# A change to a kernel

A Trainium2 kernel in raw Bass. Each change is traced through the code before it is run; then its result is given, and at the end why.

## The inputs

From the reference program:

~~~python
D_MODEL = 1024
BATCH = 1
SEQ = 1024
DEPTH = 2
DEC_BATCH = 1
DEC_SEQ = 32
PAST_LEN = 1024
CHUNK = 64
N_MEM = 256
NORM_EPS = 1e-6
NEG_INF = -1e30
N_EVEN = (DEPTH + 1) // 2
N_ODD = DEPTH // 2
GLA_HEADS = 4
GLA_DK = 64
GLA_DV = 128
GLA_QK = GLA_HEADS * GLA_DK
GLA_V = GLA_HEADS * GLA_DV
GLA_LR = 16
GLA_TAU = 16.0
SWA_HEADS = 8
SWA_KV_HEADS = 2
SWA_GROUP = SWA_HEADS // SWA_KV_HEADS
SWA_HD = 64
WINDOW = 128
WIN_CHUNKS = WINDOW // CHUNK
N_BUCKETS = 32
MAX_DIST = 128
AB_SIZES = (GLA_QK, GLA_QK, GLA_V, GLA_V, GLA_LR, SWA_HEADS * SWA_HD, SWA_KV_HEADS * SWA_HD, SWA_KV_HEADS * SWA_HD)
AB_SPLIT = tuple(int(s) for s in np.cumsum(AB_SIZES)[:-1])
AB_IN = int(sum(AB_SIZES))
AB_OUT = GLA_V + SWA_HEADS * SWA_HD
RW_HD = 64
RW_HEADS = D_MODEL // RW_HD
RW_DECAY_LORA = 64
RW_A_LORA = 64
RW_G_LORA = 128
RW_LN_EPS = 64e-5
X_HEADS = 4
X_HD = D_MODEL // X_HEADS
D_FF = ((8 * D_MODEL + 3 * 256 - 1) // (3 * 256)) * 256
f32 = jnp.float32
~~~

The reference program's inputs, by name, type and shape:

~~~text
x_prompt: float32 [1, 1024, 1024]
x_sample: float32 [1, 32, 1024]
cache_swa_k: float32 [1, 1, 128, 2, 64]
cache_swa_v: float32 [1, 1, 128, 2, 64]
state_gla: float32 [1, 1, 4, 64, 128]
state_rwkv: float32 [1, 1, 16, 64, 64]
state_shift: float32 [1, 1, 1024]
cache_mem_k: float32 [2, 1, 256, 4, 256]
cache_mem_v: float32 [2, 1, 256, 4, 256]
mem_prompt: float32 [1, 256, 1024]
rel_bias: float32 [32, 8]
norm_mix: float32 [2, 1024]
norm_xattn: float32 [2, 1024]
norm_ffn: float32 [2, 1024]
norm_mem: float32 [2, 1024]
norm_final: float32 [1024]
ab_w_in: float32 [1, 1024, 2320]
gla_w_a2: float32 [1, 16, 256]
gla_b_a: float32 [1, 256]
gla_onorm: float32 [1, 128]
swa_sink: float32 [1, 8]
ab_w_out: float32 [1, 1024, 1024]
rw_mu: float32 [1, 6, 1024]
rw_wr: float32 [1, 1024, 1024]
rw_wk: float32 [1, 1024, 1024]
rw_wv: float32 [1, 1024, 1024]
rw_wo: float32 [1, 1024, 1024]
rw_w0: float32 [1, 1024]
rw_w1: float32 [1, 1024, 64]
rw_w2: float32 [1, 64, 1024]
rw_a0: float32 [1, 1024]
rw_a1: float32 [1, 1024, 64]
rw_a2: float32 [1, 64, 1024]
rw_g1: float32 [1, 1024, 128]
rw_g2: float32 [1, 128, 1024]
rw_kk: float32 [1, 1024]
rw_ka: float32 [1, 1024]
rw_rk: float32 [1, 16, 64]
rw_lnx_w: float32 [1, 1024]
rw_lnx_b: float32 [1, 1024]
xa_wq: float32 [2, 1024, 1024]
xa_wk: float32 [2, 1024, 1024]
xa_wv: float32 [2, 1024, 1024]
xa_wo: float32 [2, 1024, 1024]
ffn_w1: float32 [2, 1024, 2816]
ffn_w3: float32 [2, 1024, 2816]
ffn_w2: float32 [2, 2816, 1024]
~~~

## The kernel

This version passes the check below. Parts that the changes do not touch are left out, as marked.

~~~python
from contextlib import ExitStack, contextmanager
import numpy as np
import concourse.bass as bass
from concourse import mybir
F32 = mybir.dt.float32
F32R = mybir.dt.float32r
ALU = mybir.AluOpType
ACT = mybir.ActivationFunctionType
AX = mybir.AxisListType
ds = bass.ds
P = 128
D = 1024
# ... lines 13 to 18 left out
C = 32
NCH = TOK // C
# ... lines 21 to 24 left out
HD = 64
# ... lines 26 to 30 left out
PAIRS = RH // 2
# ... lines 32 to 54 left out
def three_passes(nc, outs, lhs, rhs, start, stop):
    (lh, ll), (rh, rl) = lhs, rhs
# ... lines 57 to 63 left out
def gla(nc, ps, a, o, ab, gate, y, x, ones, ident):
    PB = BLK // C
    with ExitStack() as ctx:
        sb = lambda s, *shape: ctx.enter_context(nc.sbuf_tensor(f"gl_{s}", [P, *shape], F32))
        sem = lambda s: ctx.enter_context(semaphore(nc, f"gl_{s}"))
# ... lines 69 to 72 left out
        mask, keep, gain, eps, one = sb("mask", P), sb("keep", BLK), sb("gain", 1), sb("eps", 1), sb("one", 1)
        sq, rsg = sb("sq", GLA_HEADS, BLK), sb("rs", GLA_HEADS, BLK)
        z_in, qk_in, v_in, g_in = ([sem(f"{s}_in{i}") for i in range(2)] for s in ("z", "qk", "v", "g"))
        mask_in, keep_in, gain_in, init_in, set_, cleared = (
            sem(s) for s in ("mask_in", "keep_in", "gain_in", "init_in", "set", "cleared"))
# ... lines 78 to 83 left out
        A, G, S, Y, TOTAL = 0, 2, 3, 5, 7
        block = ctx.enter_context(nc.Block())
        two = lambda d, r, b: d[r:r + 2 * P, columns(b)].rearrange("(a p) t -> p a t", p=P)
        four = lambda r, b: ab[r:r + 4 * P, columns(b)].rearrange("(h p) t -> p h t", p=P)
        halves = (slice(0, HD), slice(HD, P))
        old, new = (lambda c: 2 if c == NPC else c % 2), (lambda c: 3 if c == NPC else (c + 1) % 2)
        by_chunk = lambda t: t.rearrange("r p (c t) -> r p c t", t=C)
        chunks = lambda b: slice(b * PB, (b + 1) * PB)
# ... lines 92 to 135 left out
        def _(pool):
# ... lines 137 to 139 left out
            for tile in (kp, qp):
                nc.gpsimd.memset(tile[:], 0.0).then_inc(cleared, 1)
            for b in range(BLOCKS):
                s = b % 2
                pool.wait_ge(v_in[s], 16 * (b // 2 + 1))
                if b == 0:
                    pool.wait_ge(cleared, 2)
# ... lines 147 to 159 left out
        def _(pe):
# ... lines 161 to 175 left out
            def scan(c):
# ... lines 177 to 180 left out
                for p, r in enumerate(halves):
                    mm = nc.tensor.matmul(ps[:, S + p, 0:GLA_DV], kv[r, s, 0, :], kv[r, s, 1, :], start=True, stop=True)
# ... lines 183 to 217 left out
        def _(dve):
# ... lines 219 to 228 left out
            def queries(b):
# ... lines 230 to 232 left out
                if b == 0:
                    dve.wait_ge(cleared, 2)
# ... lines 235 to 240 left out
            def add(c):
# ... lines 242 to 245 left out
                nc.vector.tensor_tensor(state[:, new(c)], ps[:, S:S + 2, 0:GLA_DV], state[:, old(c)], ALU.add).then_inc(s_added, 1)
# ... lines 247 to 298 left out
                    act.wait_ge(dec_set, b - 1)
                nc.scalar.activation(t[:, s], zz[:, s], ACT.Abs).then_inc(act_step, 1)
                act.wait_ge(act_step, 3 * b + 1)
                nc.scalar.activation(l[:, s], t[:, s], ACT.Exp, scale=-1.0).then_inc(act_step, 1)
                act.wait_ge(act_step, 3 * b + 2)
                if b == 0:
                    act.wait_ge(set_, 2)
                nc.scalar.activation(t[:, s], l[:, s], ACT.Ln, bias=one[:]).then_inc(act_step, 1)
            def grow(b):
                s = b % 2
                act.wait_ge(cums, 2 * b + 2)
                nc.scalar.activation(t[:, s], c_[:, s], ACT.Exp, scale=1.0 / GLA_TAU).then_inc(grown, 1)
                nc.scalar.activation(l[:, s], c_[:, s], ACT.Exp, scale=-1.0 / GLA_TAU).then_inc(grown, 1)
            def kv_(c):
                act.wait_ge(turned, c + 1)
                nc.scalar.activation(kv[:, c % 2], ps[:, A + c % 2, 0:2 * P].rearrange("r (n x) -> r n x", n=2), ACT.Copy)\
                    .then_inc(kv_out, 1)
            def leave(c):
                act.wait_ge(y_done, c + 1)
                nc.scalar.activation(y[:, :, c * C:(c + 1) * C].rearrange("r (p h) t -> r p h t", h=2),
                                     ps[:, Y, 0:P].rearrange("r (p h t) -> r p h t", p=2, h=2), ACT.Copy,
                                     scale=GLA_DK ** -0.5).then_inc(y_out, 1)
            def square(b, h0, h1):
                act.wait_ge(y_out, min(NCH, PB * (b + 1)))
                if b:
                    act.wait_ge(sums, GLA_HEADS * b)
                nc.scalar.activation(sq[:, h0:h1], y[:, h0:h1, columns(b)], ACT.Square).then_inc(squares, 1)
            def log(b, h, bank):
                act.wait_ge(sums, GLA_HEADS * b + h + 1)
                if b:
                    act.wait_ge(normed, b)
                nc.scalar.activation(rsg[:, h], ps[:, bank, 0:BLK], ACT.Ln, bias=eps[:], scale=1.0 / P).then_inc(logs, 1)
            def scale(b, h0, h1):
                act.wait_ge(logs, GLA_HEADS * b + h1)
                nc.scalar.activation(rsg[:, h0:h1], rsg[:, h0:h1], ACT.Exp, scale=-0.5).then_inc(scales, 1)
            def silu(b):
                act.wait_ge(g_in[b % 2], 16 * (b // 2 + 1))
                nc.scalar.activation(sg[:, b % 2], sg[:, b % 2], ACT.Silu).then_inc(gated, 1)
            soft(0)
            grow(0)
            kv_(0)
            for c in range(NCH):
                if c + 1 < NCH:
                    kv_(c + 1)
                leave(c)
                b, r = c // PB, c % PB
                if b and r == 0:
                    square(b - 1, 0, GLA_HEADS)
                if b and 1 <= r <= GLA_HEADS:
                    log(b - 1, r - 1, TOTAL)
                if b + 1 < BLOCKS:
                    if r == 1:
                        soft(b + 1)
                    if r == 5:
                        grow(b + 1)
                if b and r == 6:
                    scale(b - 1, 0, GLA_HEADS)
                if b and r == 7:
                    silu(b - 1)
                if b == BLOCKS - 1 and r == 9:
                    silu(b)
                    nc.scalar.preload_act_table_set(LN_EXP)
            b = BLOCKS - 1
            square(b, 0, 1)
            square(b, 1, 2)
            for h in range(GLA_HEADS):
                log(b, h, h)
                scale(b, h, h + 1)
                if h + 2 < GLA_HEADS:
                    square(b, h + 2, h + 3)
def delta_scan(nc, ps, a, ra_d, g_d, kbt_d, vt_d, tt_d, dec, y, p_out, s_out, x, x_d, ln, ident):
    N, SLOTS = NPC + 1, 3
    with ExitStack() as ctx:
        sb = lambda s, *shape: ctx.enter_context(nc.sbuf_tensor(f"ds_{s}", [P, *shape], F32))
        sem = lambda s: ctx.enter_context(semaphore(nc, f"ds_{s}"))
        state = sb("state", 2, PAIRS, HD)
        turned = ctx.enter_context(nc.sbuf_tensor("ds_turned", [HD, 2, PAIRS, P], F32))
        of_head = sb("of_head", 2)
        g_in, ra_in, kbt, v = (sb(s, SLOTS, PAIRS, 2, HD) for s in ("g_in", "ra_in", "kbt", "v"))
        tt = sb("tt", SLOTS, 2, PAIRS // 2, 2, HD)
# ... lines 379 to 385 stand in the diff
            sem(s) for s in ("s_done", "s_added", "state_ready", "y_done", "y_out"))
        end_turned, end_out, stored, x_in, ln_in = (sem(s) for s in ("end_turned", "end_out", "stored", "x_in", "ln_in"))
        ROWS, REST, OPENS = 2, 3, 4
        block = ctx.enter_context(nc.Block())
        chunk = lambda n: NPC if n == 0 else n - 1
        which = lambda n: 1 if n == 0 else 0
        two = lambda n: (0, 0) if n == 0 else (1 + (n - 1) // 2, (n - 1) % 2)
        last = lambda l: 2 * l
        chunks = lambda l: (2 * (l - 1), 2) if l else (NPC, 1)
        LOADS = NPC // 2 + 1
        loads = lambda l: l // SLOTS + 1
        tt_due = lambda l: 16 * (8 * loads(l) - (4 if l % SLOTS == 0 else 0))
# ... lines 398 to 403 stand in the diff
            sp.dma_start(by_pair(turned[:, 0]), a["state_rwkv"][0, 0].rearrange("h i j -> i h j")).then_inc(init_in, 16)
            for l in range(LOADS):
                if l >= SLOTS:
                    sp.wait_ge(y_done, last(l - SLOTS) + 1)
                c, w = chunks(l)
                for t, d in ((g_in, g_d), (ra_in, ra_d)):
                    sp.dma_start(t[:, l % SLOTS, :, 0:w, :], d[:, :, c:c + w, :].rearrange("p r c x -> r p c x"))\
                        .then_inc(rows_in[l % SLOTS], 16)
                if l >= SLOTS:
# ... lines 413 to 418 stand in the diff
                        .then_inc(rest_in[l % SLOTS], 16)
                if l == SLOTS:
                    sp.dma_start(x[:], x_d.rearrange("(k p) t -> p k t", p=P)).then_inc(x_in, 16)
                if 6 <= l < 14:
                    j, s, h = (l - 6) // 4, (l - 6) // 2 % 2, l % 2
                    sp.dma_start(ln[s * HD:(s + 1) * HD, j, h::2], (a["rw_lnx_w"][0], a["rw_lnx_b"][0])[j]
                                 .rearrange("(q s h d) -> s h d q", s=2, h=2, d=HD)[s, h]).then_inc(ln_in, 16)
            sp.wait_ge(end_out, 2)
            for n, dst in enumerate((p_out, s_out)):
                sp.dma_start(dst.rearrange("h i j -> i h j"), by_pair(turned[:, n])).then_inc(stored, 16)
            sp.wait_ge(stored, 32)
            sp.wait_ge(x_in, 16)
            sp.wait_ge(ln_in, 128)
        @block.gpsimd
        def _(pool):
# ... lines 434 to 439 stand in the diff
                    for h in range(2):
                        r = odd * HD + h * C
                        for sub in range(w):
                            pool.dma_start(tt[r:r + C, s, sub, :, h, C:HD], tt_d[odd, h, :, :, c + sub, :]).then_inc(got, 16)
        @block.tensor
        def _(pe):
            pe.wait_ge(init_in, 16)
            for p in range(PAIRS):
                mm = nc.tensor.transpose(ps[:, 7, p * HD:(p + 1) * HD], turned[:, 0, p, :], ident[0:HD, 0:HD])
            mm.then_inc(init_turned, 1)
            side = (slice(0, HD), slice(HD, P))
            def z_part(q, lhs, rhs, start):
                for p in range(4 * q, 4 * q + 4):
                    at = p // 2 % 2 * HD
# ... lines 454 to 461 stand in the diff
                                          skip_group_check=True)
                return mm
# ... lines 464 to 471 stand in the diff
                    pe.wait_ge(z_out, 2 * n)
                for q in range(2):
                    z_part(q, lambda p: g[:, s, p, 0], lambda p: v[:, l % SLOTS, p, sub, :], True)
                for q in range(2):
                    if n < 2:
                        pe.wait_ge(init_set, 2)
                    else:
                        pe.wait_ge(state_ready, 2 * (n - 1) + q + 1)
# ... lines 480 to 488 stand in the diff
                    for p in range(4 * q, 4 * q + 4):
                        r, at = side[p % 2], p // 2 % 2 * HD
                        mm = nc.tensor.matmul(ps[:, 2 + 2 * q + p % 2, at:at + HD],
# ... lines 492 to 497 stand in the diff
                        for h in range(2):
                            r, at = side[h], p % 4 * HD
                            mm = nc.tensor.matmul(ps[r, 2 + 2 * q, at:at + HD], kbt[r, l % SLOTS, p, sub, :], vu[r, p, :],
                                                  start=True, stop=True)
                    mm.then_inc(s_done, 1)
                y_part(n, lambda p: vu[:, p, :], lambda p: g[:, s, p, 1], False).then_inc(y_done, 1)
            pe.wait_ge(state_ready, 2 * N)
            for n in range(2):
                for p in range(PAIRS):
                    mm = nc.tensor.transpose(ps[0:HD, 2 * n + p // 4, p % 4 * P:p % 4 * P + P], state[:, n, p, :], ident[:])
# ... lines 508 to 523 stand in the diff
            for n in range(N):
                l, sub = two(n)
                S = state[:, which(n)]
                for q in range(2):
                    dve.wait_ge(z_done, 2 * n + q + 1)
                    nc.vector.tensor_copy(z[:, 2 * q:2 * q + 2, :], bank(q, 2)).then_inc(z_out, 1)
                dve.wait_ge(rest_in[l % SLOTS], 16 * REST * loads(l))
                for q in range(2):
                    dve.wait_ge(u_done, 2 * n + q + 1)
                    by_side = lambda t: half(t, q).rearrange("r (a e) i -> r e a i", e=2)
                    u = ps[:, 2 + 2 * q:4 + 2 * q, 0:2 * HD].rearrange("p e (a i) -> p e a i", i=HD)
                    nc.vector.tensor_tensor(by_side(vu), u, by_side(v[:, l % SLOTS, :, sub, :]), ALU.add)\
                        .then_inc(u_out, 1)
                for q in range(2):
                    dve.wait_ge(s_done, 2 * n + q + 1)
                    nc.vector.tensor_tensor(half(S, q), bank(2 + 2 * q), half(S, q), ALU.add).then_inc(s_added, 1)
                    dve.wait_ge(s_added, 2 * n + q + 1)
                    decay = dec[:, 4 * q:4 * q + 4, chunk(n):chunk(n) + 1].broadcast_to([P, 4, HD])
                    nc.vector.tensor_tensor(half(S, q), half(S, q), decay, ALU.mult).then_inc(state_ready, 1)
            for n in range(2):
                dve.wait_ge(end_turned, n + 1)
                nc.vector.tensor_copy(turned[:, n].rearrange("i (q a) j -> i q (a j)", q=2), ps[0:HD, 2 * n:2 * n + 2, :])\
                    .then_inc(end_out, 1)
        @block.scalar
        def _(act):
            act.wait_ge(heads_in, 16)
            def open_out(n):
                l, sub = two(n)
                act.wait_ge(rows_in[l % SLOTS], 16 * ROWS * loads(l))
                if n >= 2:
                    act.wait_ge(y_done, n - 1)
                for t, src in ((g, g_in), (ra, ra_in)):
                    for h in range(2):
                        nc.scalar.activation(t[:, n % 2, :, :, h], src[:, l % SLOTS, :, sub, :]
                                             .rearrange("r p (a t) -> r p a t", a=2), ACT.Copy, scale=of_head[:, h:h + 1])\
                            .then_inc(opened, 1)
            def empty(n):
                act.wait_ge(y_done, n + 1)
                nc.scalar.activation(y[:, :, chunk(n) * C:(chunk(n) + 1) * C],
                                     ps[:, 6 + n % 2, 0:4 * HD].rearrange("p (a t) -> p a t", a=PAIRS), ACT.Copy)\
                    .then_inc(y_out, 1)
            open_out(0)
            for n in range(N):
                if n + 1 < N:
                    open_out(n + 1)
                empty(n)
def front(nc, ps, a, o, x, h, rs, ident, ones):
    W, MT = 2 * P, NM // P
    with ExitStack() as ctx:
        sb = lambda s, *shape: ctx.enter_context(nc.sbuf_tensor(f"fr_{s}", [P, *shape], F32))
        half = lambda s, *shape: ctx.enter_context(nc.sbuf_tensor(f"fr_{s}", [P, *shape], F32R))
        sem = lambda s: ctx.enter_context(semaphore(nc, f"fr_{s}"))
        t, w, out = sb("t", 2, D), sb("w", 2, KT, W), sb("out", 2, MT, W)
        wh, wl = half("wh", 2, KT, W), half("wl", 2, KT, W)
        mh, ml = half("mh", 2, KT, NM), half("ml", 2, KT, NM)
        m = x[:, :, SEQ - NM:SEQ]
        acc, sq, g, eps, col = sb("acc", TOK), sb("sq", 2, BLK), sb("g", 3, KT), sb("eps", 1), sb("col", 2 * MT)
        ident_in, ones_set, eps_set, gain_in = sem("ident_in"), sem("ones_set"), sem("eps_set"), sem("gain_in")
        tile_in, w_in, stored = ([sem(f"{n}{s}") for s in range(2)] for n in ("tile_in", "w_in", "stored"))
        turned, copied, highs, lows, products, emptied = (
            sem(s) for s in ("turned", "copied", "highs", "lows", "products", "emptied"))
        m_squares, m_summed, m_sums, m_logs, m_scales, m_highs, m_lows = (
            sem(s) for s in ("m_squares", "m_summed", "m_sums", "m_logs", "m_scales", "m_highs", "m_lows"))
        squares, added, sums, logs, scales, x_highs, x_lows = (
            sem(s) for s in ("squares", "added", "sums", "logs", "scales", "x_highs", "x_lows"))
        block = ctx.enter_context(nc.Block())
        units = [(l, a[f"xa_w{kv}"][l], o[f"p_mem_{kv}"][l, 0].rearrange("n h d -> n (h d)"), q * W)
                 for l in range(2) for kv in "kv" for q in range(D // W)]
        N = len(units)
        tiles = [(P, a["mem_prompt"][0, i * P:(i + 1) * P, :], m, i * P) for i in range(MT)]
        tiles += [(P, a["x_prompt"][0, i * P:(i + 1) * P, :], x[:], i * P) for i in range(SEQ // P)]
        tiles += [(DEC, a["x_sample"][0], x[:], SEQ)]
        START, PER = (4, 7, 10), 4
        normed = lambda u: [KT * b + PER * (u - START[b]) + i for b in range(BLOCKS) for i in range(PER)
                            if 0 <= u - START[b] < KT // PER]
        tiles_for = (3, 6, 9)
        @block.sync
        def _(sp):
            def load_tile(j):
                tok, src, _, _ = tiles[j]
# ... lines 604 to 788 left out
        self.due, seen = [], [0, 0]
# ... lines 790 to 813 left out
def columns(b):
    return slice(b * BLK, (b + 1) * BLK)
# ... lines 816 to 828 left out
        at, before = self.place(j, b)
# ... lines 830 to 857 left out
        at, before = self.place(j, b)
# ... lines 859 to 861 left out
class Rms:
    def __init__(self, nc, ctx, name, x, rs, ones, acc=None, sq=None):
        self.nc, self.x, self.rs, self.ones = nc, x, rs, ones
        sb = lambda s, *shape: ctx.enter_context(nc.sbuf_tensor(f"{name}_{s}", [P, *shape], F32))
        sem = lambda s: ctx.enter_context(semaphore(nc, f"{name}_{s}"))
# ... lines 867 to 905 left out
class Norm(Rms):
    def __init__(self, nc, ctx, name, x, parts, gain, rs, ones, acc=None, sq=None):
# ... lines 908 to 910 left out
        self.gain_in, self.highs, self.lows = (ctx.enter_context(semaphore(nc, f"{name}_{s}"))
# ... lines 912 to 934 left out
def after_mixer(nc, ps, a, o, x, l, ys, mix, wo, rs, ident, ones, ahead=(), ending=None):
# ... lines 936 to 941 left out
    with ExitStack() as ctx:
# ... lines 943 to 970 left out
        after = Rms(nc, ctx, f"am{l}_after", x, rs, ones, norm.acc, norm.sq)
        gate = norm.sq
        sem = lambda s: ctx.enter_context(semaphore(nc, f"am{l}_{s}"))
# ... lines 974 to 1193 left out
        def _(dve):
# ... lines 1195 to 1217 left out
            def leave(n):
# ... lines 1219 to 1221 left out
                tiles, at = slice(2 * h, 2 * h + 2), slice(t0, t0 + m)
# ... lines 1223 to 1324 left out
def low_ranks(nc, ps, a, o, x, rs, x_d, cols, weights, parts, into, mix_d, pairones):
# ... lines 1326 to 1329 left out
    with ExitStack() as ctx:
        sb = lambda s, *shape: ctx.enter_context(nc.sbuf_tensor(f"lr_{s}", [P, *shape], F32))
        sem = lambda s: ctx.enter_context(semaphore(nc, f"lr_{s}"))
# ... lines 1333 to 1337 left out
        SLOTS = 5
# ... lines 1339 to 1351 left out
        count, before = [0] * SLOTS, []
# ... lines 1353 to 1355 left out
        def scale(ops, w, back, name, lo, hi):
            by = (un if back == 0 else mu)[:, MU[name]].rearrange("p (k o) -> p k o", o=1).broadcast_to([P, KT, hi - lo])
            return ops.tensor_tensor(w[:, back, :, lo:hi], w[:, 1, :, lo:hi], by, ALU.mult)
# ... lines 1359 to 1393 left out
        def _(pe):
# ... lines 1395 to 1407 left out
            def look_wa(b):
# ... lines 1409 to 1411 left out
                for half in range(2):
                    r = slice(HD * half, HD * half + HD)
# ... lines 1414 to 1438 left out
        def _(act):
# ... lines 1440 to 1460 left out
            def bend(n, mid, rows_, func):
                act.wait_ge(lowered, n + 1)
                b, r = n % BLOCKS, slice(*rows_)
# ... lines 1464 to 1512 left out
        def _(dve):
# ... lines 1514 to 1534 left out
            def rest(n):
                b, k = n // KT % BLOCKS, n % KT
                dve.wait_ge(highs, n + 1)
                cols = slice(b * BLK, b * BLK + wide(b))
# ... lines 1539 to 1559 left out
        def _(pool):
# ... lines 1561 to 1563 left out
            for n, (w, there, name, lo, hi) in enumerate(((wa, 2, "w", 0, HD), (wg, 1, "g", 0, P))):
                pool.wait_ge(wa_in if w is wa else wg_in, 16 * there)
                scale(nc.gpsimd, w, 0, name, lo, hi).then_inc(mixed_w, 1)
                pool.wait_ge(mixed_w, n + 1)
                scale(nc.gpsimd, w, 1, name, lo, hi).then_inc(scaled_g if w is wg else scaled, 1)
# ... lines 1569 to 1578 left out
def tables(nc, ps, a, x, rs, groups, parts, w_d, a_d, r_d, mix_d, beta_d, ra_d, g_d, kbt_d, vt_d, lt_d, tt_d, bonus_d, dec, ident,
# ... lines 1580 to 1582 left out
    with ExitStack() as ctx:
        sb = lambda s, *shape: ctx.enter_context(nc.sbuf_tensor(f"tb_{s}", [P, *shape], F32))
        sem = lambda s: ctx.enter_context(semaphore(nc, f"tb_{s}"))
# ... lines 1586 to 1589 left out
        V, A = sb("v", 2, TOK), sb("a", 2, TOK)
# ... lines 1591 to 1593 left out
        ra, kb, gs, kbt = rk[:, 0], rk[:, 1], gk[:, 0], gk[:, 1]
# ... lines 1595 to 1641 left out
        def tile_low(eng, ops, n):
            b, k = n // KT % BLOCKS, n % KT
            eng.wait_ge(part_highs, n + 1)
            at = slice(b * BLK, b * BLK + wide(b))
            ops.tensor_tensor(parts[1][:, k, at], ms[:, n % RING, 0:wide(b)], whole(parts[0][:, k, at]), ALU.subtract)\
# ... lines 1647 to 1684 left out
        def substitute(eng, ops, n, lo, hi, q, i):
# ... lines 1686 to 1688 left out
            r, w, m = i + 1, C - 1 - i, hi - lo
            t = inv_t[:, lo:hi, 0:r * w].rearrange("l a (r w) -> l a r w", r=r)
            if q or i:
                eng.wait_ge(added[n], (C - 1) * q + i)
            ops.tensor_tensor(t, inv_x[q][:, lo:hi, 0:r, i:i + 1].broadcast_to([lanes, m, r, w]),
                              inv_m[q][:, lo:hi, i:i + 1, i + 1:C].broadcast_to([lanes, m, r, w]), ALU.mult)\
                .then_inc(outer[n], 1)
            eng.wait_ge(outer[n], (C - 1) * q + i + 1)
            block_ = inv_x[q][:, lo:hi, 0:r, i + 1:C]
            ops.tensor_tensor(block_, block_, t, ALU.add).then_inc(added[n], 1)
        @block.sync
        def _(sp):
# ... lines 1701 to 1724 left out
            for s in range(STEPS):
# ... lines 1726 to 1739 left out
                if prepares(s):
# ... lines 1741 to 1750 left out
                    sp.dma_start(ra_d[p + 1], ra[:]).then_inc(ra_stored, 16)
# ... lines 1752 to 1775 left out
        def _(pe):
# ... lines 1777 to 1789 left out
            def cross(p, i):
# ... lines 1791 to 1796 left out
                for k in range(c0, c1):
                    for r in (slice(0, HD), slice(HD, P)):
# ... lines 1799 to 1806 left out
                for k in range(c0, c1):
                    for r in (slice(0, HD), slice(HD, P)):
                        mm = nc.tensor.matmul(ps[r, 7, (k - c0) * HD:(k - c0 + 1) * HD], kb[r, k, :], ra[r, k, :],
                                              start=True, stop=True)
                mm.then_inc(g_done, 1)
            def turn(p):
                for b in range(BLOCKS):
                    groups.wait_emptied(pe, 2 * KT + p, b)
                for i in range(3):
# ... lines 1816 to 1819 left out
                    for k in range(6 * i, min(6 * i + 6, 17)):
                        n = HD if k < 16 else C
                        for h in range(2):
                            r = slice(h * HD, (h + 1) * HD)
# ... lines 1824 to 1999 left out
        def _(dve):
# ... lines 2001 to 2025 left out
            def scaled_rows(q):
# ... lines 2027 to 2032 left out
                nc.vector.scalar_tensor_tensor(out=ra[:, :, 0:C], in0=by_c(kkn), scalar=-1.0, in1=e[:, :, 0:C],
                                               op0=ALU.mult, op1=ALU.mult).then_inc(a_done, 1)
                nc.vector.tensor_tensor(ra[:, :, C:2 * C], by_c(R), e[:, :, 1:C + 1], ALU.mult).then_inc(r_done, 1)
# ... lines 2036 to 2061 left out
            def steps(lo, hi):
                for n in range(lo, hi):
# ... lines 2064 to 2135 left out
def delta_post(nc, ps, a, y, bonus_d, g_d, pairones, cols, weights, parts):
    with ExitStack() as ctx:
        sb = lambda s, *shape: ctx.enter_context(nc.sbuf_tensor(f"do_{s}", [P, *shape], F32))
        sem = lambda s: ctx.enter_context(semaphore(nc, f"do_{s}"))
# ... lines 2140 to 2239 left out
def odd_layer(nc, ps, a, o, x, rs, ident, ones, cols):
    dram = lambda name, *shape: nc.dram_tensor(f"rw_{name}_d", shape, F32, kind="Internal").ap()
    rT, wT, aT, gT, bonus_d, x_d = (dram(s, D, TOK) for s in ("r", "w", "a", "g", "bonus", "x"))
    mix_d, beta_d = dram("mix", 2, D, TP), dram("beta", RH, TOK)
    ra, g_d, kbt_d = (dram(s, PAIRS, P, NCH, HD) for s in ("ra", "gg", "kbt"))
    vt_d = dram("vt", PAIRS, HD, NCH, HD)
    lt_d, tt_d = dram("lt", QUADS, 2, 2, 2, NCH, C, C), dram("tt", 2, 2, C, PAIRS // 2, NCH, C)
    with ExitStack() as mix:
        dec = mix.enter_context(nc.sbuf_tensor("rw_dec", [P, PAIRS, NCH], F32))
        pairones = mix.enter_context(nc.sbuf_tensor("pairones", [P, P], F32))
        with nc.cleanup_on_exit(), ExitStack() as ctx:
# ... lines 2251 to 2256 left out
            with nc.cleanup_on_exit():
                tables(nc, ps, a, x, rs, groups, parts, wT, aT, rT, mix_d, beta_d, ra, g_d, kbt_d, vt_d, lt_d, tt_d, bonus_d, dec,
# ... lines 2259 to 2261 left out
        with nc.cleanup_on_exit():
            delta_scan(nc, ps, a, ra, g_d, kbt_d, vt_d, tt_d, dec, y, o["p_rwkv"][0, 0], o["s_rwkv"][0, 0], x, x_d, ln, ident)
# ... lines 2264 to 2272 left out
def finish(nc, ps, a, o, x, rs, ident):
    pieces = [(i * P, P, o["y_prompt"][0, i * P:(i + 1) * P, :]) for i in range(SEQ // P)]
    pieces.append((SEQ, DEC, o["y_sample"][0]))
    with nc.cleanup_on_exit(), ExitStack() as ctx:
# ... lines 2277 to 2279 left out
        gain_in, normed, turned, copied = (ctx.enter_context(semaphore(nc, f"fin_{s}")) for s in
# ... lines 2281 to 2326 left out
def even_products(nc, ps, a, o, h, rs, ab, gate, y, ident):
# ... lines 2328 to 2339 left out
    with ExitStack() as ctx:
        sb = lambda s, *shape: ctx.enter_context(nc.sbuf_tensor(f"sw_{s}", [P, *shape], F32))
        sem = lambda s: ctx.enter_context(semaphore(nc, f"sw_{s}"))
# ... lines 2343 to 2353 left out
        cleared, cache_in, cache_turned, cached, passed = (
            sem(s) for s in ("cleared", "cache_in", "cache_turned", "cached", "passed"))
# ... lines 2356 to 2367 left out
        halves = (slice(0, HD), slice(HD, P))
        at = lambda c: EXT_CACHE if c == N - 1 else c * CHUNK
# ... lines 2370 to 2414 left out
        def _(pool):
            nc.gpsimd.memset(ext[:, :, 0:WINDOW], 0.0).then_inc(cleared, 1)
            nc.gpsimd.memset(ext[:, :, EXT_NEW + DEC:EXT], 0.0).then_inc(cleared, 1)
            nc.gpsimd.memset(q[:, :, TOK:SEQ + CHUNK], 0.0).then_inc(cleared, 1)
        @block.tensor
        def _(pe):
# ... lines 2421 to 2433 left out
            def gate_tile(n):
# ... lines 2435 to 2439 left out
                elif n == 0:
# ... lines 2441 to 2443 left out
            def scores(c):
                if c == 0:
                    pe.wait_ge(cached, 1)
                    pe.wait_ge(row_set, 1)
                    pe.wait_ge(cleared, 3)
# ... lines 2449 to 2505 left out
        def _(dve):
            weights.low(dve, 0)
            weights.low(dve, 1)
            def keys(j, blk):
# ... lines 2510 to 2514 left out
                for lo, hi, to in spans:
                    op = nc.vector.tensor_tensor(ext[:, j, to:to + hi - lo], bank[:, lo:hi],
                                                 rs[:, blk * BLK + lo:blk * BLK + hi], ALU.mult)
                groups.frees(op, j, blk)
            def bend(dst, j, blk, rows_=slice(0, P)):
# ... lines 2520 to 2532 left out
            def vary():
# ... lines 2534 to 2537 left out
                for v, lo, hi in ((0, 0, WINDOW), (1, 0, WINDOW - CHUNK), (3, WINDOW + DEC, KEYS)):
                    nc.vector.tensor_scalar(bias[:, v, :, lo:hi], bias[:, v, :, lo:hi], NEG, None, ALU.add).then_inc(varied, 1)
# ... lines 2540 to 2576 left out
            for j in range(GLA0):
                if j:
                    weights.low(dve, j + 1)
                for blk in range(BLOCKS):
                    if j < 2:
                        keys(j, blk)
                    elif j < 6:
                        bend(q[:, j - 2, columns(blk)], j, blk)
                    else:
                        bend(low[:, columns(blk)], j, blk, slice(0, GLA_LR))
# ... lines 2587 to 2737 left out
~~~

## The check

Each version is built for the chip and then run in the instruction-level simulator with its race detector on. The run must end, and the outputs must be finite and agree with the reference within bounds. A version can fail by a data race, a semaphore race, a deadlock, NaN or inf, wrong values, a read of memory that it has not written, or a refusal by the build. The simulator fills memory that was never written with NaN and refuses most reads of bytes that still belong to an earlier tile. The race detector takes semaphore waits and drains, with what follows from them, as order. Queue order serves between TensorE's matmuls and transposes, except in the row-tile case below; on another engine it does not order a compute instruction's write after an earlier compute instruction's read, whatever the distance. It also counts as data races, when nothing orders them, two engines on one PSUM bank and 32-partition quadrant, reads included; two matmuls from different row tiles of one tiling mode into one bank and quadrant; and two Pool instructions in which different Q7 cores both read or both write the same 16 partitions, the cores being counted from each operand's start partition. A wait on an engine's compute instruction covers its earlier compute instructions. Most reads of SBUF or PSUM bytes last written under another tensor's name are refused, padding included.

## Change 1, to the kernel above

~~~diff
--- before.py
+++ after.py
@@ -379,7 +379,8 @@
         g, ra = (sb(s, 2, PAIRS, 2, 2, C) for s in ("g", "ra"))
         z, vu = sb("z", PAIRS // 2, HD), sb("vu", PAIRS, HD)
         heads_in, init_in, init_turned, init_set = sem("heads_in"), sem("init_in"), sem("init_turned"), sem("init_set")
-        cleared, opened = sem("cleared"), sem("opened")
+        tt_cleared, v_cleared = ([sem(f"{t}_cleared{s}") for s in range(SLOTS)] for t in ("tt", "v"))
+        opened = sem("opened")
         rows_in, rest_in, tt_in = ([sem(f"{t}{s}") for s in range(SLOTS)] for t in ("rows_in", "rest_in", "tt_in"))
         z_done, z_out, u_done, u_out = sem("z_done"), sem("z_out"), sem("u_done"), sem("u_out")
         s_done, s_added, state_ready, y_done, y_out = (
@@ -398,6 +399,9 @@
         half = lambda t, q: t[:, 4 * q:4 * q + 4, :]
         bank = lambda b, w=4: ps[:, b, 0:w * HD].rearrange("p (a i) -> p a i", i=HD)
         by_pair = lambda t: t.rearrange("i p (h j) -> i (p h) j", h=2)
+        def clear(ops, at):
+            ops.memset(tt[:, at], 0.0).then_inc(tt_cleared[at], 1)
+            ops.memset(v[:, at], 0.0).then_inc(v_cleared[at], 1)
         @block.sync
         def _(sp):
             sp.dma_start(of_head[:], a["c_heads"][1]).then_inc(heads_in, 16)
@@ -413,6 +417,8 @@
                     sp.wait_ge(y_done, last(l - SLOTS) + 2)
                 sp.dma_start(kbt[:, l % SLOTS, :, 0:w, :], kbt_d[:, :, c:c + w, :].rearrange("p r c x -> r p c x"))\
                     .then_inc(rest_in[l % SLOTS], 16)
+                if l < SLOTS:
+                    sp.wait_ge(v_cleared[l], 1)
                 for h in range(2):
                     sp.dma_start(v[h * HD:h * HD + C, l % SLOTS, :, 0:w, :],
                                  vt_d[:, h * C:(h + 1) * C, c:c + w, :].rearrange("p s c x -> s p c x"))\
@@ -434,6 +440,10 @@
             for l in range(LOADS):
                 if l >= SLOTS:
                     pool.wait_ge(y_done, last(l - SLOTS) + 1)
+                elif l:
+                    clear(nc.gpsimd, l)
+                if l < SLOTS:
+                    pool.wait_ge(tt_cleared[l], 1)
                 c, w = chunks(l)
                 s, got = l % SLOTS, tt_in[l % SLOTS]
                 for odd in range(2):
@@ -454,8 +464,8 @@
                     mm = nc.tensor.matmul(ps[side[p % 2], q, at:at + HD], lhs(p).rearrange("r h t -> r (h t)"), rhs(p),
                                           start=start and p < 4 * q + 2, stop=not start, skip_group_check=True)
                 return mm
-            def y_part(n, lhs, rhs, start):
-                for p in range(PAIRS):
+            def y_part(n, lhs, rhs, start, pairs=range(PAIRS)):
+                for p in pairs:
                     at = p // 2 * HD
                     mm = nc.tensor.matmul(ps[side[p % 2], 6 + n % 2, at:at + HD], lhs(p),
                                           rhs(p).rearrange("r h t -> r (h t)"), start=start and p < 2, stop=not start,
@@ -464,8 +474,6 @@
             for n in range(N):
                 (l, sub), s = two(n), n % 2
                 S = state[:, which(n)]
-                if l < 2:
-                    pe.wait_ge(cleared, (7, 14)[l])
                 pe.wait_ge(rest_in[l % SLOTS], 16 * REST * loads(l))
                 pe.wait_ge(opened, OPENS * (n + 1))
                 if n:
@@ -480,9 +488,10 @@
                     z_part(q, lambda p: ra[:, s, p, 0], lambda p: S[:, p, :], False).then_inc(z_done, 1)
                 if n >= 2:
                     pe.wait_ge(y_out, n - 1)
-                y_part(n, lambda p: S[:, p, :], lambda p: ra[:, s, p, 1], True)
                 pe.wait_ge(tt_in[l % SLOTS], tt_due(l))
                 for q in range(2):
+                    if q == 0:
+                        y_part(n, lambda p: S[:, p, :], lambda p: ra[:, s, p, 1], True, range(2))
                     pe.wait_ge(z_out, 2 * n + q + 1)
                     if n:
                         pe.wait_ge(s_added, 2 * (n - 1) + q + 1)
@@ -492,6 +501,7 @@
                                               tt[r, l % SLOTS, sub, p // 2].rearrange("r h t -> r (h t)"),
                                               z[r, p // 2, :], start=True, stop=True)
                     mm.then_inc(u_done, 1)
+                y_part(n, lambda p: S[:, p, :], lambda p: ra[:, s, p, 1], True, range(2, PAIRS))
                 for q in range(2):
                     pe.wait_ge(u_out, 2 * n + q + 1)
                     for p in range(4 * q, 4 * q + 4):
@@ -508,16 +518,8 @@
                 mm.then_inc(end_turned, 1)
         @block.vector
         def _(dve):
+            clear(nc.vector, 0)
             nc.vector.memset(state[:, 0], 0.0).then_inc(init_set, 1)
-            for lo, hi in ((0, 1), (1, SLOTS)):
-                nc.vector.memset(tt[:, lo:hi, :, :, :, 0:C].rearrange("s l c p h t -> s (l c p h) t"), 0.0)\
-                    .then_inc(cleared, 1)
-                for r in range(4):
-                    r_ = slice(r * C, (r + 1) * C)
-                    nc.vector.memset(tt[r_, lo:hi, :, :, 1 - r % 2, C:HD].rearrange("s l c p t -> s (l c p) t"), 0.0)\
-                        .then_inc(cleared, 1)
-                    if r % 2:
-                        nc.vector.memset(v[r_, lo:hi], 0.0).then_inc(cleared, 1)
             dve.wait_ge(init_turned, 1)
             nc.vector.tensor_copy(state[:, 1], bank(7, PAIRS)).then_inc(init_set, 1)
             dve.wait_ge(init_set, 2)
~~~

### Trace

1. Hunks in order.
 - Semaphores: `cleared` goes. `tt_cleared[0..2]` and `v_cleared[0..2]` come.
 - New helper `clear(ops, at)`: memsets of `tt[:, at]` and `v[:, at]`.
 - Sync queue: for `l < SLOTS` a wait on `v_cleared[l]` ahead of the two `v` DMAs.
 - Pool queue: clears slots 1 and 2, and waits on `tt_cleared[l]` for l = 0, 1, 2.
 - `y_part` takes `pairs`.
 - PE: the wait on `cleared` goes.
 - PE: the wait on `tt_in` now precedes all the state part of y; pairs 0 and 1 run before the first u half, pairs 2 to 7 after both halves.
 - DVE: the old partial memsets go and `clear(nc.vector, 0)` comes.

2. Sizes. TOK is 1024 + 32 = 1056, so NCH = 33, NPC = 32, N = 33, LOADS = 17. Growth is five semaphores net and no SBUF. The function holds about 35 semaphores against the 256 on the core, of which some are reserved, so this closes.

3. Is each memset operand legal? `v[:, at]` is [128, 8, 2, 64]. `tt[:, at]` is [128, 2, 4, 2, 64], partition plus four free dims, fully contiguous within a slot. The Trainium skill gives an operand a partition count plus a 4-D pattern, so four free dims fit even without merging. The removed `v[r_, lo:hi]` with hi - lo = 2 had the same rank, [32, 2, 8, 2, 64]. GpSimd does memset in SBUF, and neither operand is in PSUM. Both Pool memsets start at partition 0, so core k keeps its partitions 16k to 16k+15 in each. This closes.

4. Are all `v` bytes written before PE and DVE read them? Slot 0 is cleared by DVE, slots 1 and 2 by Pool at l = 1 and l = 2, all 128 partitions. The DMAs then fill partitions 0-31 and 64-95. Partitions 32-63 and 96-127 stay zero, as the old odd-r memsets made them.
 - Order from memset to DMA: `sp.wait_ge(v_cleared[l], 1)` precedes both `v` DMAs.
 - Order to the readers: `rest_in` gets one kbt and two v increments, 48 per load. PE and DVE wait `16 * REST * loads(l)`, which is 48 for l = 0, 1, 2. Reaching 48 needs both v DMAs complete, hence the memset too.
 - Load 3 returns to slot 0 with only the `y_done` waits. The memset of slot 0 is already behind PE's wait for n = 0, so it is ordered. `clear` is not run again for l >= 3, so the zero rows are kept.

5. The same for `tt`. The Pool DMAs write partitions r to r+31 and columns C:HD at h only; everything else must be zero. The old code zeroed columns 0:C and the opposite h; the new one zeroes the whole slot first.
 - l = 0: `pool.wait_ge(tt_cleared[0], 1)` orders the DVE memset before the DMA.
 - l = 1: `clear(nc.gpsimd, 1)`, then a wait on its own semaphore. Needed, since a DMA issued by Pool is not ordered by the queue, and present.
 - l = 2: likewise.
 - l = 3: only `y_done >= last(0) + 1 = 1`, which follows PE's reads of step 0.
 - PE reads `tt` after `tt_due`: l = 0 gives 16 * (8 - 4) = 64 for four DMAs; l = 1 gives 128 for eight; l = 16, slot 1, loads = 6, gives 768 for 48 DMAs. All full counts, so the removed `cleared` wait is covered through the DMA.

6. Do the new waits make a cycle? DVE's `clear` comes first in its block and waits for nothing. Pool at l = 0 needs only that. Pool at l = 1 and 2 clears before any `y_done` wait. Sync at l = 0 needs DVE, at l = 1 and 2 needs Pool, which does not wait for sync there. The `init_in` DMA is issued before the loop, so PE's transposes and DVE's `init_turned` proceed. No cycle.

7. Semaphore races: each of the six has exactly one increment and a wait for 1 by one queue. Nothing else can meet them. Pool does not wait for its `v` memset, but it issues no DMA into `v`. Closed.

8. Now PE, n = 0. After the z parts and `tt_in`, at q = 0 pairs 0 and 1 write bank 6: p = 0 partitions 0-63, p = 1 partitions 64-127, columns 0-63, both with `start=True`. That clears the written bits of bank 6 in all four quadrants. The u matmuls start in banks 2, 3 for q = 0 and 4, 5 for q = 1. The Trainium skill limits a `first_mm` to its own 2 KiB bank, so bank 6 keeps its bits. Pairs 2 to 7 then evaluate `start and p < 2` as false and write columns 64-255, whose bits are clear: they overwrite. The last `y_part(..., False)` adds to all pairs. Does anything in bank 6 get cleared after pair 2 begins? No start matmul goes there again until n = 2. The sum and its order per element are unchanged.

9. Can DVE change `S` before the delayed pairs 2 to 7 read it? DVE's writes of `half(S, q)` follow `dve.wait_ge(s_done, 2 * n + q + 1)`. The s matmuls carrying that increment are issued after `y_part(..., range(2, PAIRS))`, and a wait on them covers earlier PE instructions. For n = 5 the thresholds are 11 and 12, both issued after the delayed part. The write of `vu` after `u_done` touches a tile the delayed part does not read. Closed by the placement before the `u_out` loop.

10. Can `ra[:, s]` be overwritten? `open_out(n + 2)` waits `y_done >= n + 1`, raised by the final y matmul of step n, later still. At n = 32 nothing further opens.

11. PSUM banks. Before any y matmul, for n >= 2, PE waits `y_out >= n - 1`, so step n - 2 has left the bank. For n = 31, bank 7, that is 30 empties, steps 0 to 29. At n = 1 bank 7 held the initial transposes; `init_set >= 2` covers the DVE copy. During the delayed part DVE may read banks 2 to 5 and ACT bank 6 + (n - 1) % 2; PE is in 6 + n % 2. No shared bank.

12. Row tiles. All y matmuls contract over 128 partitions. The u matmuls contract over 64, each row tile to its own bank (`p % 2`). The s matmuls write bank 2 + 2q after `u_out`, and the next u waits `s_added`. Putting y matmuls between the u halves and the s part brings no two row tiles into one bank and quadrant.

13. Could moving `tt_in` ahead of the y part block? For l = 3 Pool needs `y_done >= 1`, raised by step 0, while PE stands at n = 5. For l = 16 it needs `y_done >= 27`, step 26, while PE stands at n = 31. Both are behind it.

14. Weighing: no fault was found. The riskiest new access is the delayed reading of `S` by pairs 2 to 7, closed by `dve.wait_ge(s_done, 2 * n + q + 1)`; next is the DMA over freshly cleared slots, closed by the `v_cleared` and `tt_cleared` waits. The forecast is that the version passes.

Verdict before the run: it passes the check (chance of passing: 95 in 100).

### Result

The version passed the check. It also gave the right result on a Trainium2 chip.

## Why change 1 passed

A near version failed with a data race:

~~~text
RaceCondition: Serialization hazard (Pool instruction with Q7 core 2 writing SBUF partitions 32-47 then Pool instruction with Q7 core 0 writing SBUF partitions 32-47): the earlier instruction is Pool instruction #455 and engine Pool is only synchronized with Pool instructions through #442 when the current instruction issues; two Q7 cores both reading, or both writing, the same 16 SBUF partitions at the same time can corrupt data and hang the Pool engine (seen on trn2 hardware). Make the Pool engine wait for the earlier instruction's completion before it issues the current one.
Earlier instruction:
[cut]
~~~

From that version to this one (the hunks that bear on the fault; 4 others are left out):

~~~diff
--- before.py
+++ after.py
@@ -400,10 +401,6 @@
         by_pair = lambda t: t.rearrange("i p (h j) -> i (p h) j", h=2)
         def clear(ops, at):
-            ops.memset(tt[:, at, :, :, :, 0:C].rearrange("s c p h t -> s (c p h) t"), 0.0).then_inc(cleared[at], 1)
-            for r in range(4):
-                r_ = slice(r * C, (r + 1) * C)
-                ops.memset(tt[r_, at, :, :, 1 - r % 2, C:HD].rearrange("s c p t -> s (c p) t"), 0.0).then_inc(cleared[at], 1)
-                if r % 2:
-                    ops.memset(v[r_, at], 0.0).then_inc(cleared[at], 1)
+            ops.memset(tt[:, at], 0.0).then_inc(tt_cleared[at], 1)
+            ops.memset(v[:, at], 0.0).then_inc(v_cleared[at], 1)
         @block.sync
         def _(sp):
@@ -442,4 +441,8 @@
                 if l >= SLOTS:
                     pool.wait_ge(y_done, last(l - SLOTS) + 1)
+                elif l:
+                    clear(nc.gpsimd, l)
+                if l < SLOTS:
+                    pool.wait_ge(tt_cleared[l], 1)
                 c, w = chunks(l)
                 s, got = l % SLOTS, tt_in[l % SLOTS]
@@ -449,6 +452,4 @@
                         for sub in range(w):
                             pool.dma_start(tt[r:r + C, s, sub, :, h, C:HD], tt_d[odd, h, :, :, c + sub, :]).then_inc(got, 16)
-                if 0 < l < SLOTS:
-                    clear(nc.gpsimd, l)
         @block.tensor
         def _(pe):
~~~

The weak spot is having Pool do the clearing. The rule comes from the message and the check's text: two Pool instructions conflict when different Q7 cores write the same 16 partitions without a completion wait between them, and the cores are counted from each operand's start partition.

In the near version, `clear` on Pool issued a full-height memset of `tt[:, at, :, :, :, 0:C]`, where core 2 writes partitions 32-47. Memsets on `tt[r_, ...]` and `v[r_, at]` followed with nothing waiting between them. For `r = 1` they start at partition 32, so core 0 writes 32-47. The full-height memset and the `tt` memset at `r = 1` are the likely pair. Their columns differ, yet the message objects to the partitions alone.

The passing version has `ops.memset(tt[:, at], 0.0)` and `ops.memset(v[:, at], 0.0)`. Both start at partition 0, so each core keeps its own 16 partitions from one memset to the next.

Clearing whole slots also touches bytes that the loads fill. `sp.wait_ge(v_cleared[l], 1)` and `pool.wait_ge(tt_cleared[l], 1)` put each memset before its DMAs. The full `rest_in` and `tt_in` counts then cover the removed wait on `cleared`. The delayed reads of `S` are closed by `dve.wait_ge(s_done, 2 * n + q + 1)`, whose matmuls are issued after them.

The trace in hindsight. The forecast was right. Step 3 decided it for the near version's hazard: "Both Pool memsets start at partition 0, so core k keeps its partitions 16k to 16k+15 in each." Steps 4, 5 and 9 close the load order and the delayed state reads. The recount holds: 48 per load on `rest_in`; 64, 128 and 768 on `tt_in`; `s_done` thresholds 11 and 12 at n = 5; `y_done` 27 for l = 16. Step 2 and the last trips rest on `TOK` and `NPC`, whose definitions are left out. The pass settles the doubt about operand rank in step 3 for the build, and the deadlock questions in steps 6 and 13. The closing step ranks the reads of `S` as the riskiest access, while the near run shows that the Pool start partitions also mattered.

To carry over. When memsets move from VectorE to Pool, compare the start partitions of successive Pool operands: a full-height write followed by one starting at partition 32 puts two Q7 cores on the same 16 partitions unless Pool waits for completion between them. If a clear is widened over bytes that a DMA fills, check that the DMA's issuer waits for that clear.
